# A change to a kernel

A Trainium2 kernel in raw Bass. Each change is traced through the code before it is run; then its result is given, and at the end why.

## The inputs

From the reference program:

~~~python
D_MODEL = 1024
BATCH = 1
SEQ = 512
DEPTH = 2
GRID_W = 64
CTX_LEN = 256
N_HEADS = 8
QK_NOPE = 64
QK_ROPE = 32
V_HEAD = 64
Q_LORA = 384
KV_LORA = 256
W_ATTN_IN = Q_LORA + KV_LORA + QK_ROPE
ATTN_SCALE = 1.0 / math.sqrt(QK_NOPE + QK_ROPE)
Q_BLOCK = 128
ROPE_THETA = 10000.0
FOURIER_GROUPS = 6
FOURIER_GROUP_W = 64
W_FOURIER = FOURIER_GROUPS * FOURIER_GROUP_W
SSM_GROUP_W = 16
SSM_GROUPS = 24
SSM_STATE = 64
W_SSM = SSM_GROUPS * SSM_GROUP_W
W_IN = W_ATTN_IN + W_FOURIER + W_SSM
N_BRANCH = 3
D_FF = 4 * D_MODEL
EPS = 1e-6
kernel_name = "hybrid_mla_fnet_s5_prefix_block"
~~~

The reference program's inputs, by name, type and shape:

~~~text
x: float32 [1, 512, 1024]
c: float32 [1, 1024]
ctx: float32 [1, 256, 1024]
c_ctx: float32 [1024]
ada_w: float32 [2, 1024, 6144]
ada_b: float32 [2, 6144]
ln1: float32 [2, 1024]
ln2: float32 [2, 1024]
w_in: float32 [2, 1024, 1440]
q_norm: float32 [2, 384]
w_uq: float32 [2, 384, 768]
kv_norm: float32 [2, 256]
w_ukv: float32 [2, 256, 1024]
ssm_a_re: float32 [2, 2, 24, 64]
ssm_a_im: float32 [2, 2, 24, 64]
ssm_log_step: float32 [2, 2, 24]
ssm_b_re: float32 [2, 2, 24, 64, 16]
ssm_b_im: float32 [2, 2, 24, 64, 16]
ssm_c_re: float32 [2, 2, 24, 16, 64]
ssm_c_im: float32 [2, 2, 24, 16, 64]
ssm_d: float32 [2, 384]
w_glu: float32 [2, 384, 384]
b_glu: float32 [2, 384]
w_br_attn: float32 [2, 512, 1024]
w_br_fourier: float32 [2, 384, 1024]
w_br_ssm: float32 [2, 384, 1024]
w_gate: float32 [2, 1024, 3072]
b_gate: float32 [2, 3072]
w_out: float32 [2, 1024, 1024]
w_mlp1: float32 [2, 1024, 4096]
w_mlp2: float32 [2, 4096, 1024]
final_norm: float32 [1024]
~~~

## The kernel

This version passes the check below. Parts that the changes do not touch are left out, as marked.

~~~python
from contextlib import ExitStack
import numpy as np
import concourse.bass as bass
from concourse import mybir
F32 = mybir.dt.float32
F32R = mybir.dt.float32r
ALU = mybir.AluOpType
ACT = mybir.ActivationFunctionType
AXX = mybir.AxisListType.X
P = 128
D = 1024
KD = D // P
LAT, CTX = 512, 256
TOK = LAT + CTX
DEPTH = 2
# ... lines 16 to 31 left out
FOLD_ROWS = ((0, 96), (96, FOLDS))
# ... lines 33 to 42 left out
ENDS = (2, 5, 9)
# ... lines 44 to 46 left out
    before, between = 16, 5 - (l == 0)
# ... lines 48 to 51 left out
RAW_SLOTS, W_SLOTS = 2, 4
ADA_TILES = 48
ADA_BLOCKS = ADA_TILES // 8
ADA_FIRST, ADA_MIXER = 2, ADA_BLOCKS - 1
# ... lines 56 to 62 left out
def dot_plan():
    items, c, t, free = [], None, 0, 0
    for col, layer, first, n, start in DOT_KINDS:
# ... lines 66 to 69 left out
        for a in range(first, first + n):
# ... lines 71 to 75 left out
DOT_ITEMS = dot_plan()
# ... lines 77 to 84 left out
FIRST_GATE = (1, 3)
KEY_SUMS = (3, 0)
def gate_tile(k):
    return GATES + k
# ... lines 89 to 95 stand in the diff
             (((0, 1), (1, 1), (2, 1), (0, 0)), ((1, 0), (2, 0), (0, 1), (1, 1))))
EARLY = tuple(np.cumsum([0, 2 * KD, 4 * GROUPS, DEPTH * ADA_TILES, DEPTH * 2 * KD, P]).tolist())
class Signal:
    def __init__(self, sem, book):
        self.sem, self.book, self.new = sem, book, {}
        self.n, self.body, self.first = 0, None, 0
    def mark(self, key, by=1):
        self.n += by
        self.new[key] = (self.n, self.body)
        return by
    def at(self, key, turn=0):
        n, body = self.book.get(key, (1, None))
        if body is not None:
            n = turn * self.book["loop", body] + n
        return n
    def start_loop(self, name):
        self.body, self.first = name, self.n
    def end_loop(self, turns):
        k = self.n - self.first
# ... lines 115 to 117 left out
def build(nc, A, out, book):
    ctx = ExitStack()
    with ctx:
        BASE = 1152
        EXTRA, CONST = BASE, BASE + 15744
        RING = CONST + 8640
        HREG = RING + (RAW_SLOTS + 2 * W_SLOTS) * KD * P * 4
        REST = HREG + 2 * KD * TOK * 4
        def at(name, off, shape, dt=F32):
            return nc.alloc_sbuf_tensor_at(name, shape, dt, offset=off)
        place = [CONST]
        def const(name, shape):
            t = at(name, place[0], shape)
            n = 4
            for s in shape[1:]:
                n *= s
            place[0] += -(-n // 32) * 32
            assert place[0] <= RING
            return t
        early = const("early", [P, EARLY[-1]])
# ... lines 138 to 142 left out
        ada_b = part(2).rearrange("p (l t) -> p l t", l=DEPTH)
        ln = part(3).rearrange("p (l w k) -> p l w k", l=DEPTH, w=2)
        ident = part(4)
        ones = const("ones", [P, P])
        rope = const("rope", [P, TOK])
        ada = const("ada", [P, DEPTH, ADA_TILES, 2])
        gain = const("gain", [P, DEPTH, 2, KD, 2])
        fnorm = const("fnorm", [P, KD])
        qkn = const("qkn", [P, DEPTH, KQ + KKV])
        b_gate = const("b_gate", [P, DEPTH, 3 * KD])
        b_glu = const("b_glu", [P, DEPTH, 3])
        ssm_d = const("ssm_d", [P, DEPTH, 3])
        svec = const("svec", [P, KD, 32])
        eps_col = const("eps_col", [P, 1])
        a8 = const("a8", [P, DEPTH, 2, 2, GROUPS])
        nmx = const("nmx", [P, 4])
# ... lines 159 to 164 stand in the diff
        hh = at("hh", HREG, [P, KD, TOK], F32R)
        hl = at("hl", HREG + KD * TOK * 4, [P, KD, TOK], F32R)
        def rest(name, off, shape, dt=F32):
            return at(name, REST + off, shape, dt)
# ... lines 169 to 176 left out
        gl = (at("gl0", EXTRA, [P, 3, TOK]), at("gl1", HREG + 36864, [P, 3, TOK]))
# ... lines 178 to 237 left out
        s5 = [Tables(), Tables()]
# ... lines 239 to 243 left out
        L0.b_in = rest("b_in0", 16896, [P, 2, GROUPS, GP])
# ... lines 245 to 254 left out
        L1.b_in = rest("b_in1", W + 5120, [P, 2, GROUPS, GP])
# ... lines 256 to 259 left out
        L1.c_in = rest("c_in1", W + 15360, [P, 2, GROUPS, GP])
        L1.bbz = rest("bbz1", W + 18432, [P, 2, 2, GROUPS, GP])
        L1.vsb = rest("vsb1", W + 24576, [P, 2, 15 * GP])
# ... lines 263 to 270 stand in the diff
        dot_w = [at(f"dot_w{j}", EXTRA + 4096 * j, [P, D]) for j in range(DOT_SLOTS)]
        rows_first = rest("rows_first", 7168, [P, 2, 256])
        rows_mixer = at("rows_mixer", EXTRA + 12288, [P, 256])
        ps = ctx.enter_context(nc.psum_tensor("ps", [P, 4, 1024], F32))
# ... lines 275 to 290 left out
        ada_used = signal("ada_used")
        ada_row = signal("ada_row")
        ada_turned = signal("ada_turned")
        ada_ready = signal("ada_ready")
# ... lines 295 to 298 left out
        ones_ready = signal("ones_ready")
        ada_full = [signal(f"ada_full{u}") for u in range(16)]
# ... lines 301 to 304 left out
        prep_loaded = signal("prep_loaded")
# ... lines 306 to 324 left out
        hi_ready = signal("hi_ready")
        lo_ready = signal("lo_ready")
# ... lines 327 to 424 left out
        def high_step(pe, p, w, k, n):
            for ww in (whi, wlo):
                for h, a, b in halves_of(n):
                    pe.matmul(bank(p, h, a, b), ww[:, w % W_SLOTS, k * P:(k + 1) * P], hh[:, k, a:b],
                              start=(k == 0 and ww is whi), stop=False)
        def low_step(pe, p, w, k, n):
            for h, a, b in halves_of(n):
                ins = pe.matmul(bank(p, h, a, b), whi[:, w % W_SLOTS, k * P:(k + 1) * P], hl[:, k, a:b],
                                start=False, stop=(k == KD - 1))
            return ins
# ... lines 435 to 513 left out
        def pe_start(pe, key, n, w):
            pe.wait_ge(x_add.sem, x_add.at(added(key, KD - 2, 1)))
            for h in range(2):
                a, b = h * (n // 2), (h + 1) * (n // 2)
                for k in range(KD):
                    pe.wait_ge(hi_ready.sem, hi_ready.at((*key, k, h)))
# ... lines 520 to 525 left out
                    pe.wait_ge(lo_ready.sem, lo_ready.at((*key, k, h)))
# ... lines 527 to 535 left out
        def pe_first_sums(pe):
            key = (0, 1)
            pe.wait_ge(sq_used.sem, sq_used.at((key, KD - 1)))
            for b in range(TOK // P):
                ins = pe.matmul(ps[:, 3, 2 * b:2 * b + 2], sqa[:, b * P:b * P + P], ones[:, 0:2],
                                start=True, stop=True, skip_group_check=True)
            ins.then_inc(sq_summed.sem, sq_summed.mark(key))
        def pe_first_spread(pe):
# ... lines 544 to 565 stand in the diff
            w, slot = ada_slot(s)
            pe.wait_ge(ada_full[slot].sem, ada_full[slot].at(s))
            for j in range(4):
                ins = pe.matmul(sums[32 * j:32 * j + 32], svec[:, u, :], w[:, 256 * j:256 * j + 256],
                                start=(u == 0), stop=(u == 7))
            ins.then_inc(ada_used.sem, ada_used.mark(s))
        def pe_turn(pe, i):
            _, rows, o = ada_home(i)
            o = o.rearrange("p (q j c) -> p q j c", q=2, c=2)
            pe.wait_ge(ada_row.sem, ada_row.at(i))
            for q in range(2):
                ins = pe.matmul(o[:, q], rows[:, q * P:(q + 1) * P], pick, start=True, stop=True, skip_group_check=True)
            ins.then_inc(ada_turned.sem, ada_turned.mark(i))
        def act_rows(act, i):
            sums, rows, _ = ada_home(i)
            act.wait_ge(ada_used.sem, ada_used.at(8 * i + 7))
            if i in ADA_AFTER:
                act.wait_ge(ada_turned.sem, ada_turned.at(ADA_AFTER[i]))
            act.copy(rows, sums).then_inc(ada_row.sem, ada_row.mark(i))
        def dve_ada(dve, i):
            l, b = divmod(i, ADA_BLOCKS)
            o = ada_home(i)[2].rearrange("p (q j c) -> p q j c", q=2, c=2)
            dve.wait_ge(ada_turned.sem, ada_turned.at(i))
            dve.tensor_tensor(ada[:, l, 8 * b:8 * b + 8, :].rearrange("p (j q) c -> p q j c", q=2), o,
                              ada_b[:, l, 8 * b:8 * b + 8].rearrange("p (j q) -> p q j", q=2).unsqueeze(3).to_broadcast(
                                  [P, 2, 4, 2]), ALU.add).then_inc(ada_ready.sem, ada_ready.mark(i))
            dve.wait_ge(ada_ready.sem, ada_ready.at(i))
        def act_vector(act, i):
            _, c, t = DOT_ITEMS[i]
# ... lines 595 to 600 left out
        def dve_dot(dve, i):
            _, c, t, l, at_ = DOT_ITEMS[i]
# ... lines 603 to 606 left out
            dve.scalar_tensor_tensor(w[:, :], w[:, :], 1.0, ps[:, 2, :], ALU.mult, ALU.mult,
                                     accum_out=ada[:, l, at_, c:c + 1]).then_inc(dot_used.sem, dot_used.mark(i))
            if l == 0 and c and at_ % 2:
                dve.wait_ge(dot_used.sem, dot_used.at(i))
                dve.tensor_tensor(ada[:, 0, at_ - 1:at_ + 1, :], ada[:, 0, at_ - 1:at_ + 1, :],
                                  ada_b[:, 0, at_ - 1:at_ + 1].unsqueeze(2).to_broadcast([P, 2, 2]), ALU.add).then_inc(
                                      ada_ready.sem, ada_ready.mark(("row", at_)))
        def dve_dots_done(dve):
            dve.wait_ge(dot_used.sem, dot_used.at(len(DOT_ITEMS) - 1))
            two = 2 * KD
            dve.tensor_tensor(ada[:, 1, 0:two, :], ada[:, 1, 0:two, :],
                              ada_b[:, 1, 0:two].unsqueeze(2).to_broadcast([P, two, 2]), ALU.add)
# ... lines 619 to 626 stand in the diff
            dve.scalar_tensor_tensor(gain[:, l, w, k0:k1, 0:n], ada[:, l, r0:r0 + k1 - k0, 0:n], 1.0,
                                     ln[:, l, w, k0:k1].unsqueeze(2).to_broadcast([P, k1 - k0, n]),
# ... lines 629 to 644 stand in the diff
        def half_bank(l, h):
            return ps[:, 3, 512 * (h % 2):512 * (h % 2) + 512]
        def kernel_bank(l, c):
            return ps[:, 3, 512:752] if l else ps[:, 2 if c < 2 else 3, 512 * (c % 2):512 * (c % 2) + 240]
        def pe_half(pe, l, h):
# ... lines 650 to 653 left out
            for j in range(2):
                for ri in range(2):
                    ins = pe.transpose(half_bank(l, h)[:, (2 * j + ri) * P:(2 * j + ri + 1) * P],
                                       s5[l].bin[c % len(s5[l].bin)][:, ri, 2 * (h % 2) + j].rearrange("p s q -> p (s q)"), ident[:, :])
            ins.then_inc(prep_pe.sem, prep_pe.mark((l, "bin", h)))
        def pe_kernels(pe, l, c):
# ... lines 660 to 664 left out
            o, cz = kernel_bank(l, c), s5[l].cz[c % len(s5[l].cz)]
# ... lines 666 to 672 left out
        def act_half(act, l, h):
# ... lines 674 to 681 left out
            act.copy(o.rearrange("p g r s -> p (g r s)"), half_bank(l, h)).then_inc(
# ... lines 683 to 687 left out
        def act_kernels(act, l, c):
# ... lines 689 to 692 left out
            act.copy(s5[l].vsb[:, u, :], kernel_bank(l, c)).then_inc(prep_act.sem, prep_act.mark((l, "v", c)))
        def store_outputs(sp, l, c):
            u = c % len(s5[l].cz)
            sp.wait_ge(prep_dve.sem, prep_dve.at((l, "out", c)))
            sp.dma_start(cout_d[l].rearrange("p (r g s) -> p r g s", r=2, g=GROUPS)[:, :, SG * c:SG * c + SG, :],
                         s5[l].cz[u][:, :, :, 1:CH + 1, :].rearrange("p r g a b -> p r g (a b)")).then_inc(
# ... lines 699 to 713 left out
        def step_sizes(act, l):
            if l:
                act.wait_ge(prep_loaded.sem, prep_loaded.at(l))
# ... lines 717 to 727 left out
        def pe_layer(pe, l):
# ... lines 729 to 735 left out
            def first_tiles(tiles, k):
                pe.wait_ge(hi_ready.sem, hi_ready.at((l, 1, k)))
                for i in tiles:
                    high_step(pe, i, t0 + i, k, TOK)
                pe.wait_ge(lo_ready.sem, lo_ready.at((l, 1, k)))
                for i in tiles:
                    ins = low_step(pe, i, t0 + i, k, TOK)
                    if k == KD - 1:
                        ins.then_inc(w_used.sem, w_used.mark(t0 + i))
# ... lines 745 to 769 left out
            if l == 0:
                for i in range(2):
                    wait_w(pe, i)
                    for h, a, b in halves_of(TOK):
                        pe.wait_ge(hi_ready.sem, hi_ready.at((0, 1, 0) if h else "piece"))
                        for ww in (whi, wlo):
                            pe.matmul(bank(i, h, a, b), ww[:, i, 0:P], hh[:, 0, a:b], start=(ww is whi), stop=False)
# ... lines 777 to 799 stand in the diff
                tile(4, 1)
                pe.wait_ge(in_dve.sem, in_dve.at((0, 2)))
                tile(5, 2)
# ... lines 803 to 871 left out
            pe.wait_ge(ones_ready.sem, ones_ready.at(("rounded", l)))
# ... lines 873 to 943 left out
            order = slots(l)
            for s, (what, k) in enumerate(order):
                p = TURN[s % 4]
                if s < 4:
                    if p in FOLD_BANK[l]:
                        pe.wait_ge(fr_evac.sem, fr_evac.at((l, FOLD_BANK[l].index(p))))
                    elif l and p == FIRST_GATE[1]:
                        pe.wait_ge(g_ready.sem, g_ready.at((l, 0)))
                elif order[s - 4][0] == "gate":
                    pe.wait_ge(g_ready.sem, g_ready.at((l, order[s - 4][1])))
                elif order[s - 4][0] == "y":
                    pe.wait_ge(y_evac.sem, y_evac.at((l, order[s - 4][1])))
                elif order[s - 4][0] == "glu":
                    pe.wait_ge(glu_sig.sem, glu_sig.at((l, order[s - 4][1])))
# ... lines 958 to 981 left out
            def branch(seq):
# ... lines 983 to 995 left out
                first = ENDS[j] + 1 - len(xs)
# ... lines 997 to 1143 left out
        block = ctx.enter_context(nc.Block())
        @block.tensor
        def _(pe):
# ... lines 1147 to 1156 stand in the diff
            pe_sums(pe, (DEPTH, 1), LAT, 1)
            pe_spread(pe, (DEPTH, 1), LAT, 1)
        w_main = A["w_main"]
        n_all = DEPTH * N_TILES
# ... lines 1161 to 1167 stand in the diff
                    sp.wait_ge(w_split.sem, 2 * (t - RAW_SLOTS + 1))
                sp.dma_start(raw[:, t % RAW_SLOTS, :], w_main[t]).then_inc(raw_full[t % RAW_SLOTS].sem, 16)
            def load_dot(i):
                u, item = i % DOT_SLOTS, DOT_ITEMS[i]
                if item[0] == "vector":
                    v = A["c_rows"][item[1]]
                    src = bass.AP(v.tensor, v.offset, [(0, P), (1, D)])
                else:
                    src = A["ada_dot"][ROW5_FIRST + item[4] - ROW5 if item[3] == 0 else item[4]]
                sp.dma_start(dot_w[u][:], src).then_inc(dot_full[u].sem, dot_full[u].mark(i, 16))
# ... lines 1178 to 1194 stand in the diff
                    (store_outputs if what == "out" else store_kernels)(sp, 0, c)
                for c in range(S5_PARTS):
                    if t == MLP + OUT_TABLES[c] + TABLE_LAG + 6:
                        store_outputs(sp, 1, c)
                        store_kernels(sp, 1, c)
                if t == BRANCHES + RAW_SLOTS - 1:
# ... lines 1201 to 1203 left out
                    for step in range(8 * ADA_FIRST, 8 * ADA_MIXER):
                        if step >= 8 * ADA_FIRST + 3:
                            sp.wait_ge(ada_used.sem, ada_used.at(step - 3))
                        load_ada(step)
# ... lines 1208 to 1227 left out
        def _(pool):
            def split(t0, u, i):
# ... lines 1230 to 1237 left out
                pool.tensor_scalar(whi[:, u, :], raw[:, u % 2, :], 1.0, 0.0, ALU.mult, ALU.add).then_inc(
# ... lines 1239 to 1257 left out
        def act_first_root(act):
            act.wait_ge(sq_summed.sem, sq_summed.at((0, 1)))
            act.activation(root[:, :], ps[:, 3, 0:TOK // 64], ACT.Sqrt, bias=eps_col[:, 0:1],
                           scale=1.0 / D).then_inc(rms_ready.sem, rms_ready.mark((0, 1)))
        def act_root(act, key, n, h):
            act.wait_ge(sq_summed.sem, sq_summed.at((key, h)))
            act.activation(root_h[:, h, 0:n // 128], norm_bank(n, h)[:, 0:n // 128], ACT.Sqrt, bias=eps_col[:, 0:1],
                           scale=1.0 / D).then_inc(rms_ready.sem, rms_ready.mark((key, h)))
# ... lines 1266 to 1288 left out
        def act_hi_half(act, key, n, k, h):
# ... lines 1290 to 1292 left out
            for _, a, b, s in half_spans(n)[h]:
                c = a - h * (n // 2)
                ins = act.activation(hh[:, k, a:b], nt_home(key, n, k, h)[:, c:c + b - a], ACT.Identity,
                                     bias=ada[:, l, at_, s:s + 1])
            ins.then_inc(hi_ready.sem, hi_ready.mark((*key, k, h)))
        def act_hi(act, l, w, n, k):
            at_ = ada_tile(0 if w == 1 else 3, k)
            pieces = (l, w, k) == (0, 1, 0)
            act.wait_ge(nt_ready.sem, nt_ready.at("piece" if pieces else (l, w, k)))
            for s, (a, b) in enumerate(spans(n)):
                if pieces and s:
                    act.wait_ge(nt_ready.sem, nt_ready.at((l, w, k)))
                ins = act.activation(hh[:, k, a:b], nt[:, k % 2, a:b], ACT.Identity, bias=ada[:, l, at_, s:s + 1])
                if pieces and s == 0:
                    ins.then_inc(hi_ready.sem, hi_ready.mark("piece"))
            ins.then_inc(hi_ready.sem, hi_ready.mark((l, w, k)))
# ... lines 1309 to 1320 stand in the diff
                load_c(act, 0)
            else:
                act_norm(act, (1, 1), TOK)
            if l == 0:
                act.wait_ge(lo_ready.sem, lo_ready.at((0, 1, KD - 1)))
            else:
                act.wait_ge(lo_ready.sem, lo_ready.at((1, 1, KD - 1, 1)))
# ... lines 1328 to 1334 left out
            def evacuate(i, dst, p):
                act.wait_ge(w_used.sem, w_used.at(l * N_TILES + i))
                m = TOK if i < 6 else n
                act.copy(halved(dst[:, 0:m], m), pair(p, m)).then_inc(in_act.sem, in_act.mark((l, i)))
# ... lines 1339 to 1360 left out
            def shared_key():
                act.wait_ge(w_used.sem, w_used.at(l * N_TILES + 5))
                act.copy(halved(kk[64:128, 1, :], TOK), pair(2, TOK, 64, P)).then_inc(in_act.sem, in_act.mark((l, 5)))
# ... lines 1364 to 1372 left out
            def load_transforms():
                for dst, src in ((dft_l, "dft_l"), (dft_c, "dft_c"), (c64, "c64")):
                    act.dma_start(dst[:], A[src]).then_inc(dft_in.sem, dft_in.mark(l, 16))
# ... lines 1376 to 1452 left out
            for b in range(n // P):
# ... lines 1454 to 1459 left out
                act.copy(o, v[:, :, :, TWINS:TWINS + ALONE]).then_inc(fr_pq.sem, fr_pq.mark((l, b)))
# ... lines 1461 to 1494 left out
            def states_late():
                act.wait_ge(scan.sem, scan.at((l, NC - 1)))
                act.copy(o[0:64, SCAN_EARLY - NCC:NCL], v[0:64, SCAN_EARLY:NC]).then_inc(
# ... lines 1498 to 1500 left out
                act.dma_start(wglu[:].rearrange("p k m -> p (k m)"), A["w_glu"][l]).then_inc(
# ... lines 1502 to 1516 left out
            def copy_keys(h2, j, p=2):
                act.wait_ge(k_done.sem, k_done.at((l, h2)))
                act.copy(kkh[0:64, j, :], ps[64 * j:64 * j + 64, p, 0:TOK]).then_inc(k_hi.sem, k_hi.mark((l, h2, j)))
            def copy_query(h2, j, p):
                act.wait_ge(ropes.sem, ropes.at(("q", l, h2, j)))
                act.copy(qqh[:, j, 0:n], ps[:, p, 0:n]).then_inc(q_hi.sem, q_hi.mark((l, h2, j)))
            order = slots(l)
            y0, glu0 = order.index(("y", 0)), order.index(("glu", 0))
            for s, (what, k) in enumerate(order):
# ... lines 1526 to 1536 left out
                elif what == "gate":
# ... lines 1538 to 1543 left out
                    if s == glu0 - 2:
                        for i in range(3):
                            gelu_y(i)
                        act.dma_start(vws[0][:], A["w_v"][l, 0]).then_inc(vw_in[0].sem, vw_in[0].mark((l, 0), 16))
                elif what == "glu":
# ... lines 1549 to 1553 left out
                    if k == 2:
                        for q, hi, src, kts, m in ((1, zkvh, zkv, KKV, TOK), (0, zqh, zq, KQ, n)):
                            act.wait_ge(sn_scale.sem, sn_scale.at((l, q)))
                            for i in range(kts):
                                act.copy(hi[:, i, 0:m], src[:, i, 0:m]).then_inc(z_hi.sem, z_hi.mark((l, q, i)))
# ... lines 1559 to 1572 left out
            for h2 in range(4):
                if h2 < 3:
                    if h2:
                        act.wait_ge(v_done.sem, v_done.at((l, h2 - 1)))
                    act.dma_start(vws[(h2 + 1) % 2][:], A["w_v"][l, h2 + 1]).then_inc(
# ... lines 1578 to 1589 left out
                act.copy(vv[:].rearrange("p b v -> p (b v)"), ps[:, 3 if h2 else VALUES_PAIR[l], 0:TOK]).then_inc(
                    v_act.sem, v_act.mark((l, h2)))
                for u, (j, b) in enumerate(units):
                    if u + 1 < len(units):
                        exponent(u + 1)
                    if h2 == 1 and u < 6:
# ... lines 1596 to 1598 left out
                        act.copy(hi[:, u % 3, 0:n], src[:, u % 3, 0:n]).then_inc(os_hi.sem, os_hi.mark((l, u)))
# ... lines 1600 to 1605 left out
                    k0 = 0 if b < 4 else 4
                    act.copy(pts[pt_slot(l, h2, g)][:, j, k0:6, q0:q0 + P],
                                              ps[:, 2, k0 * P:TOK].rearrange("p (k q) -> p k q", q=P)).then_inc(
# ... lines 1609 to 1613 left out
                if h2 == 3:
                    act.wait_ge(pv_done.sem, pv_done.at((l, 3, groups - 2)))
                    load_gates(1)
                    if l == 0:
                        act.wait_ge(ada_turned.sem, ada_turned.at(ADA_MIXER - 1))
# ... lines 1619 to 1625 left out
                act.copy(oah[:, h2, 0:n], ps[:, 3, 0:n]).then_inc(oh_ready.sem, oh_ready.mark((l, h2)))
            act.wait_ge(oh_ready.sem, oh_ready.at((l, 3)))
            act.dma_start(x[:, :, :], A["x_t"] if l == 0 else x_d).then_inc(x_in.sem, x_in.mark(("out", l), 16))
# ... lines 1629 to 1635 left out
            act.wait_ge(lo_ready.sem, lo_ready.at((l, 2, KD - 1, 1)))
# ... lines 1637 to 1665 left out
        def load_ab(act, l):
            act.dma_start(s5[l].abuf[:, 0:3, :], A["ssm_a"][l]).then_inc(prep_loaded.sem, prep_loaded.mark((l, "a"), 16))
            act.dma_start(s5[l].b_in[:], A["ssm_b"][l]).then_inc(prep_loaded.sem, prep_loaded.mark(l, 16))
        def load_c(act, l):
            act.dma_start(s5[l].c_in[:], A["ssm_c"][l]).then_inc(prep_c_loaded.sem, prep_c_loaded.mark(l, 16))
        @block.scalar
        def _(act):
            act.dma_start(early[:], A["early"]).then_inc(early_in.sem, early_in.mark(0, 16))
            act.wait_ge(ones_ready.sem, ones_ready.at(1))
            act.activation(sm[:, 0:1], eps_col[:, 0:1], ACT.Silu).then_inc(silu_ready.sem, silu_ready.mark("table"))
            act.wait_ge(early_in.sem, early_in.at(0))
            act.activation(svec[:, :, 0:2], cvec, ACT.Silu).then_inc(silu_ready.sem, silu_ready.mark(0))
# ... lines 1678 to 1687 stand in the diff
            for k in range(1, KD, 2):
                act.wait_ge(fin_ready.sem, fin_ready.at((k, 1)))
                act.dma_start(out[:, k, LAT // 2:], xo[:, k, LAT // 2:]).then_inc(odd_stored.sem, odd_stored.mark(k, 16))
            act.wait_ge(odd_stored.sem, odd_stored.at(KD - 1))
        def add_squares(dve, key, k, n, h=None):
# ... lines 1693 to 1696 left out
            if k:
                dve.tensor_tensor(sqa[:, a:b], sqt[:, 0, a:b] if k == 1 else sqa[:, a:b], sqt[:, k % 2, a:b],
                                  ALU.add).then_inc(sq_used.sem, sq_used.mark((key, k) if h is None else (key, k, h)))
        def first_invert(dve):
# ... lines 1701 to 1705 left out
            dve.tensor_tensor(diag[:, :].rearrange("p (b t) -> p b t", t=P), ident[:, :].unsqueeze(1).to_broadcast(shape),
                              root[:, 0:TOK // 64:2].unsqueeze(2).to_broadcast(shape), ALU.mult).then_inc(
# ... lines 1708 to 1717 left out
        def normalised(dve, key, n, k, h):
# ... lines 1719 to 1726 left out
            if k >= 2:
                dve.wait_ge(lo_ready.sem, lo_ready.at((*key, k - 2, h)))
# ... lines 1729 to 1736 left out
        def low_half(dve, key, n, k, h):
# ... lines 1738 to 1740 left out
            dve.wait_ge(hi_ready.sem, hi_ready.at((*key, k, h)))
# ... lines 1742 to 1746 left out
            ins.then_inc(lo_ready.sem, lo_ready.mark((*key, k, h)))
        def residual_half(dve, key, n, k, h, w):
# ... lines 1749 to 1752 left out
            l, row = (key[0], 2) if key[1] == 2 else (key[0] - 1, 5)
# ... lines 1754 to 1784 left out
        def dve_norm(dve, l, w, n, first=0, last=KD):
            def lo(k):
                dve.wait_ge(hi_ready.sem, hi_ready.at((l, w, k)))
                at_ = ada_tile(0 if w == 1 else 3, k)
                for s, (a, b) in enumerate(spans(n)):
                    ins = dve.scalar_tensor_tensor(hl[:, k, a:b], nt[:, k % 2, a:b], ada[:, l, at_, s:s + 1],
                                                   hh[:, k, a:b].bitcast(F32), ALU.add, ALU.subtract)
                ins.then_inc(lo_ready.sem, lo_ready.mark((l, w, k)))
            dve.wait_ge(rstd_spread.sem, rstd_spread.at((l, w)))
            for k in range(first, last):
                if k >= 2:
                    dve.wait_ge(lo_ready.sem, lo_ready.at((l, w, k - 2)))
                for s, (a, b) in enumerate(spans(n)):
                    ins = dve.scalar_tensor_tensor(nt[:, k % 2, a:b], x[:, k, a:b], gain[:, l, w - 1, k, s:s + 1],
                                                   ps[:, 3, a:b], ALU.mult, ALU.mult)
                    if (l, w, k, s) == (0, 1, 0, 0):
                        ins.then_inc(nt_ready.sem, nt_ready.mark("piece"))
                ins.then_inc(nt_ready.sem, nt_ready.mark((l, w, k)))
                if k > first:
                    lo(k - 1)
            lo(last - 1)
        def rotate(dve, src, part, second, n, key):
# ... lines 1807 to 1811 left out
            dve.tensor_tensor(part[64:96, 0:n], second[64:96, 0:n], part[64:96, 0:n], ALU.add).then_inc(
                ropes.sem, ropes.mark((*key, 2)))
        def dve_layer(dve, l):
            n, ncl = (TOK, NC) if l == 0 else (LAT, NCL)
            order = slots(l)
            def inputs(i):
                dve.wait_ge(w_used.sem, w_used.at(l * N_TILES + i))
                dve.tensor_copy(zs[:, i, :, :].rearrange("p s (h c) -> p s h c", h=2),
# ... lines 1820 to 1831 stand in the diff
                for i in range(3):
                    inputs(i)
                table_rows(dve, 0)
# ... lines 1835 to 1837 left out
                dve.tensor_scalar(b_gate[:], b_gate[:], 0.5, None, ALU.mult).then_inc(
                    ada_ready.sem, ada_ready.mark("gate"))
# ... lines 1840 to 1842 left out
                dve.tensor_copy(ones_r[:], ones[:]).then_inc(ones_ready.sem, ones_ready.mark(("rounded", 0)))
                dve.wait_ge(c_stored[0].sem, c_stored[0].at((0, 3)))
            else:
                for i in range(3):
                    inputs(i)
                dve.tensor_copy(ones_r[:], ones[:]).then_inc(ones_ready.sem, ones_ready.mark(("rounded", 1)))
# ... lines 1849 to 1853 left out
            def scale(q, src, rs, kts, m):
                if q == 0:
                    dve.tensor_scalar(qkn[:, l, 0:KQ], qkn[:, l, 0:KQ], SCALE, None, ALU.mult).then_inc(
                        rstd_ready.sem, rstd_ready.mark((l, "gain")))
                    dve.wait_ge(rstd_ready.sem, rstd_ready.at((l, "gain")))
# ... lines 1859 to 1881 left out
            def steps_apart(first, last):
                for c in range(first, last):
# ... lines 1884 to 1887 left out
                    dve.tensor_tensor(ss[:, c + 1], ss[:, c + 1], turned[:, 0], ALU.add).then_inc(
                        scan.sem, scan.mark((l, c, "sum")))
                    dve.wait_ge(scan.sem, scan.at((l, c, "sum")))
                    dve.tensor_tensor(ss[:, c + 1], ss[:, c + 1], turned[:, 1, ::-1, :], ALU.add).then_inc(
                        scan.sem, scan.mark((l, c)))
            def steps(first, last):
# ... lines 1894 to 1896 left out
                for c in range(first, last):
# ... lines 1898 to 1901 left out
                    dve.tensor_tensor(terms[:, 0], terms[:, 0], terms[:, 1, ::-1, :], ALU.add).then_inc(
                        scan.sem, scan.mark((l, c, "sum")))
                    dve.wait_ge(scan.sem, scan.at((l, c, "sum")))
                    dve.tensor_tensor(ss[:, c + 1], ss[:, c + 1], terms[:, 0], ALU.add).then_inc(
# ... lines 1906 to 1911 left out
            def fold(u):
                rows = FOLD_ROWS[u][1] - FOLD_ROWS[u][0]
# ... lines 1914 to 1967 left out
            for i in range(3):
                dve.wait_ge(y_in[i].sem, y_in[i].at(l))
                y = yp[:, i, 0:n].rearrange("p (s c) -> p s c", s=CH)
                dve.scalar_tensor_tensor(y, zs[:, i, :, 0:ncl], ssm_d[:, l, i:i + 1], y, ALU.mult, ALU.add).then_inc(
# ... lines 1972 to 2068 left out
            for m in range(KD):
                dve.wait_ge(gl_in[m % 2].sem, gl_in[m % 2].at((l, m)))
                for j in range(3):
# ... lines 2072 to 2076 left out
                    dve.scalar_tensor_tensor(halved((acc, tmp, tmp)[j][:, 0:n], n), halved(gl[m % 2][:, j, 0:n], n), 1.0,
                                             pair(3 * m + j, n), ALU.add, ALU.mult).then_inc(
                                                 br_dve.sem, br_dve.mark((l, m, j)))
                    if j == 1:
                        dve.wait_ge(br_dve.sem, br_dve.at((l, m, 1)))
                        dve.tensor_tensor(acc[:, 0:n], acc[:, 0:n], tmp[:, 0:n], ALU.add).then_inc(
# ... lines 2083 to 2085 left out
                    if j == 2:
                        dve.wait_ge(br_dve.sem, br_dve.at((l, m, 2)))
                        dve.tensor_tensor(mf[:, m % 2, 0:n], acc[:, 0:n], tmp[:, 0:n], ALU.add).then_inc(
# ... lines 2089 to 2104 left out
            dve.wait_ge(lo_ready.sem, lo_ready.at((l, 2, KD - 1, 1)))
            base = l * N_TILES + MLP
            for t in range(QUARTERS * 16 - 4):
# ... lines 2108 to 2119 left out
                else:
                    m -= KD
                    dve.wait_ge(w_used.sem, w_used.at(base + t))
                    if l == 0 and q == 0 and m % 2 == 0:
                        dve.wait_ge(ada_ready.sem, ada_ready.at(("row", ROW5 + m + 1)))
# ... lines 2125 to 2149 left out
            do(dve, dve.tensor_tensor(o, a, b, op), key or ("step", steps_done[0]))
# ... lines 2151 to 2156 left out
            do(dve, dve.scalar_tensor_tensor(o, a, c, b, op1, op2), key or ("step", steps_done[0]))
# ... lines 2158 to 2167 left out
        def coefficients(dve, l):
            a_re, a_im, dt_, dr, th, r, t = (small(l, i) for i in (0, 1, 3, 4, 5, 7, 11))
            if l:
                dve.wait_ge(prep_loaded.sem, prep_loaded.at(l))
# ... lines 2172 to 2202 left out
        def doubled(dve, l, by):
            pw8, (t1, t2) = s5[l].pw8, s5[l].t_in
            src, dst, f = pw8[:, 1:1 + by], pw8[:, 1 + by:1 + 2 * by], pw8[:, by]
            br, bi = (f[:, c].unsqueeze(1).to_broadcast([P, by, GROUPS]) for c in range(2))
            ta, tb = (v[:, 0:by * GROUPS].rearrange("p (a b) -> p a b", b=GROUPS) for v in (t1, t2))
            cmul(dve, dst[:, :, 0], dst[:, :, 1], src[:, :, 0], src[:, :, 1], br, bi, ta, tb, False, (l, "power", by))
# ... lines 2209 to 2228 left out
        def input_weights(dve, l):
            b_in, bb, (t1, t2) = s5[l].b_in, s5[l].bbz[:, 1], s5[l].t_in
            dve.wait_ge(prep_loaded.sem, prep_loaded.at(l))
# ... lines 2232 to 2254 left out
        def input_tables(dve, l, c):
            turns = len(s5[l].bin)
            if c >= turns:
                dve.wait_ge(prep_pe.sem, prep_pe.at((l, "bin", 2 * (c - turns) + 1)))
            wide(dve, s5[l].bbz[:, 1], s5[l].p_in, SG * c, CH, s5[l].bin[c % turns], s5[l].t_in, False, (l, "bin", c))
        def output_tables(dve, l, c):
            turns = len(s5[l].cz)
# ... lines 2262 to 2269 left out
            wide(dve, s5[l].c_in, s5[l].p_out, SG * c, CH + 2, s5[l].cz[u], s5[l].t_out, True, (l, "out", c))
        @block.vector
        def _(dve):
            dve.memset(svec[:], 0.0).then_inc(ones_ready.sem, ones_ready.mark("svec"))
            dve.memset(ones[:], 1.0).then_inc(ones_ready.sem, ones_ready.mark(0))
# ... lines 2275 to 2289 stand in the diff
            book[s.name] = s.new
def lay_out(inp):
    f = np.ascontiguousarray
    a = {k: np.asarray(v) for k, v in inp.items()}
    L = DEPTH
    rows = np.concatenate([a["x"][0], a["ctx"][0]], 0)
    t = {"x_t": f(rows.T.reshape(KD, P, TOK).transpose(1, 0, 2))}
    def tiles(w):
        k, m = w.shape
        return w.reshape(k // P, P, m // P, P).transpose(2, 1, 0, 3).reshape(m // P, P, k)
# ... lines 2300 to 2307 stand in the diff
    t["fnorm"] = f(cols(a["final_norm"]))
    t["qkn"] = f(np.concatenate([cols(a["q_norm"]), cols(a["kv_norm"])], -1))
    t["b_gate"] = f(cols(a["b_gate"]))
# ... lines 2311 to 2318 left out
    for l in range(L):
# ... lines 2320 to 2322 left out
        kr = np.concatenate([kr, kr[:, swap]], 1)
        f0, s0 = r0 + ROPE, r0 + ROPE + 384
        w = np.concatenate([w[:, s0:], w[:, QL:r0], kr, kr, w[:, :QL], w[:, f0:s0]], 1)
# ... lines 2326 to 2362 left out
        np.eye(P, dtype=np.float32))], 1))
# ... lines 2364 to 2390 left out
    for _ in range(2):
# ... lines 2392 to 2398 left out
~~~

## The check

Each version is built for the chip and then run in the instruction-level simulator with its race detector on. The run must end, and the outputs must be finite and agree with the reference within bounds. A version can fail by a data race, a semaphore race, a deadlock, NaN or inf, wrong values, a read of memory that it has not written, or a refusal by the build. The simulator fills memory that was never written with NaN and refuses most reads of bytes that still belong to an earlier tile.

## Change 1, to the kernel above

~~~diff
--- before.py
+++ after.py
@@ -89,7 +89,7 @@
 def pair_tile(h2):
     return GATES + N_GATES + h2
 def ada_tile(row, k):
-    return (k // 4) * 8 + 4 * row + k % 4 if row < 2 else row * KD + k
+    return (k // 2) * 4 + 2 * row + k % 2 if row < 2 else row * KD + k
 FULL = 4
 SUMS_AT, SPREAD_AT = 2, 4
 END_BANKS = ((((2, 0), (2, 1), (1, 0), (1, 1)), ((0, 0), (0, 1), (2, 0), (2, 1))),
@@ -159,6 +159,7 @@
         sm = const("sm", [P, 4])
         rsm = const("rsm", [P, 4])
         root_h = const("root_h", [P, 2, 6])
+        pick_two = const("pick_two", [P, 2, 2])
         raw = at("raw", RING, [P, RAW_SLOTS, KD * P])
         whi = at("whi", RING + RAW_SLOTS * 4096, [P, W_SLOTS, KD * P], F32R)
         wlo = at("wlo", RING + (RAW_SLOTS + W_SLOTS) * 4096, [P, W_SLOTS, KD * P], F32R)
@@ -263,8 +264,8 @@
         L1.p_out = at("p_out1", EXTRA + 8192, [P, CH + 2, 2, GROUPS])
         L1.p_in = at("p_in1", EXTRA + 10112, [P, CH, 2, GROUPS])
         binT = at("binT", EXTRA + 11648, [P, SG, 2, P])
-        first_at = ([HREG + 4096 * j for j in (0, 1, 2, 6, 7, 8)] + [REST + 89088, REST + 93184]
-                    + [HREG + 4096 * j for j in (3, 4, 5, 9, 10, 11)] + [REST + 105472, REST + 109568])
+        first_at = ([HREG + 4096 * j for j in (0, 1, 6, 7, 2, 8)] + [REST + 89088, REST + 93184]
+                    + [HREG + 4096 * j for j in (3, 4, 9, 10, 5, 11)] + [REST + 105472, REST + 109568])
         ada_first = [at(f"ada_first{j}", o, [P, D]) for j, o in enumerate(first_at)]
         ada_mixer = [at(f"ada_mixer{j}", o, [P, D]) for j, o in enumerate(
             [EXTRA + 4096 * j for j in range(3)])]
@@ -544,22 +545,51 @@
             key = (0, 1)
             pe.wait_ge(diag_ready.sem, diag_ready.at(key))
             pe.matmul(ps[:, 3, 0:512], ones[:, :], diag[:, 0:512], start=True, stop=True)
-            pe_ada(pe, 6)
-            pe_ada(pe, 7)
             pe.matmul(ps[:, 3, 512:TOK], ones[:, :], diag[:, 512:TOK], start=True, stop=True).then_inc(
                 rstd_spread.sem, rstd_spread.mark(key))
-            pe_turn(pe, 0)
         pick = ident[:, :].rearrange("p (j s) -> p j s", s=32)[:, :, 0:2]
         def ada_home(i):
-            if i < ADA_FIRST:
-                o = ps[:, 2, 512 * i:512 * i + 512]
-                return o[:, 0:256], rows_first[:, i], o[:, 256:272]
             return ps[:, 3, 768:1024], rows_mixer[:, :], ps[:, 3, 768:784]
         def ada_slot(s):
-            if s < 8 * ADA_FIRST:
-                return ada_first[s], s
             s -= 8 * ADA_FIRST
             return ada_mixer[s % 3], s % 3
+        def first_home(i):
+            o = ps[:, 2, 512 * (i % 2):512 * (i % 2) + 512]
+            return o[:, 0:256], rows_first[:, i % 2], o[:, 256:264].rearrange("p (q j c) -> p q j c", q=2, c=2)
+        def pe_first(pe, s):
+            i, u = divmod(s, 4)
+            sums = first_home(i)[0]
+            if u == 0 and i >= 2:
+                pe.wait_ge(ada_row.sem, ada_row.at(("first", i - 2)))
+                pe.wait_ge(ada_ready.sem, ada_ready.at(("gain", 0, 0, 2 * (i - 2))))
+            pe.wait_ge(ada_full[s].sem, ada_full[s].at(s))
+            for k in range(2):
+                for j in range(2):
+                    r = 32 * (2 * k + j)
+                    ins = pe.matmul(sums[r:r + 32], svec[:, 2 * u + k, :], ada_first[s][:, 512 * k + 256 * j:512 * k + 256 * j + 256],
+                                    start=(u == 0), stop=(u == 3))
+            ins.then_inc(ada_used.sem, ada_used.mark(("first", s)))
+        def pe_first_turn(pe, i):
+            _, rows, o = first_home(i)
+            if i == 0:
+                pe.wait_ge(ones_ready.sem, ones_ready.at("pick"))
+            pe.wait_ge(ada_row.sem, ada_row.at(("first", i)))
+            for q in range(2):
+                ins = pe.matmul(o[:, q], rows[:, q * P:(q + 1) * P], pick_two[:, :, :], start=True, stop=True, skip_group_check=True)
+            ins.then_inc(ada_turned.sem, ada_turned.mark(("first", i)))
+        def act_first_rows(act, i):
+            sums, rows, _ = first_home(i)
+            act.wait_ge(ada_used.sem, ada_used.at(("first", 4 * i + 3)))
+            if i >= 2:
+                act.wait_ge(ada_turned.sem, ada_turned.at(("first", i - 2)))
+            act.copy(rows, sums).then_inc(ada_row.sem, ada_row.mark(("first", i)))
+        def dve_first(dve, i):
+            o = first_home(i)[2]
+            dve.wait_ge(ada_turned.sem, ada_turned.at(("first", i)))
+            dve.tensor_tensor(ada[:, 0, 4 * i:4 * i + 4, :].rearrange("p (j q) c -> p q j c", q=2), o,
+                              ada_b[:, 0, 4 * i:4 * i + 4].rearrange("p (j q) -> p q j", q=2).unsqueeze(3).to_broadcast(
+                                  [P, 2, 2, 2]), ALU.add).then_inc(ada_ready.sem, ada_ready.mark(("first", i)))
+            dve.wait_ge(ada_ready.sem, ada_ready.at(("first", i)))
         def pe_ada(pe, s):
             i, u = divmod(s, 8)
             sums = ada_home(i)[0]
@@ -619,8 +649,9 @@
             dve.tensor_tensor(ada[:, 1, two:, 0], ada[:, 1, two:, 0], ada_b[:, 1, two:], ALU.add).then_inc(
                 ada_ready.sem, ada_ready.mark("dots"))
             dve.wait_ge(ada_ready.sem, ada_ready.at("dots"))
+            for k in range(0, KD, 2):
+                dve_gain(dve, 1, 0, k, k + 2, 2)
             for k in (0, KD // 2):
-                dve_gain(dve, 1, 0, k, k + KD // 2, 2)
                 dve_gain(dve, 1, 1, k, k + KD // 2, 1)
         def dve_gain(dve, l, w, k0, k1, n):
             r0 = ada_tile((1, 4)[w], k0)
@@ -629,16 +660,16 @@
                                      ALU.add, ALU.mult).then_inc(ada_ready.sem, ada_ready.mark(("gain", l, w, k0)))
             dve.wait_ge(ada_ready.sem, ada_ready.at(("gain", l, w, k0)))
         def first_gain_constant(dve, i):
-            k0 = 4 * i
-            dve.scalar_tensor_tensor(gain[:, 0, 0, k0:k0 + 4], ada_b[:, 0, 8 * i + 4:8 * i + 8].unsqueeze(2).to_broadcast([P, 4, 2]),
-                                     1.0, ln[:, 0, 0, k0:k0 + 4].unsqueeze(2).to_broadcast([P, 4, 2]),
+            k0 = 2 * i
+            dve.scalar_tensor_tensor(gain[:, 0, 0, k0:k0 + 2], ada_b[:, 0, 4 * i + 2:4 * i + 4].unsqueeze(2).to_broadcast([P, 2, 2]),
+                                     1.0, ln[:, 0, 0, k0:k0 + 2].unsqueeze(2).to_broadcast([P, 2, 2]),
                                      ALU.add, ALU.mult).then_inc(ada_ready.sem, ada_ready.mark(("constant", i)))
         def first_gain(dve, i):
-            k0 = 4 * i
-            o = ada_home(i)[2].rearrange("p (q j c) -> p q j c", q=2, c=2)[:, :, 2:4]
-            g = gain[:, 0, 0, k0:k0 + 4, :].rearrange("p (j q) c -> p q j c", q=2)
-            dve.tensor_tensor(o, o, ln[:, 0, 0, k0:k0 + 4].rearrange("p (j q) -> p q j", q=2).unsqueeze(3).to_broadcast(
-                [P, 2, 2, 2]), ALU.mult).then_inc(ada_ready.sem, ada_ready.mark(("scaled", i)))
+            k0 = 2 * i
+            o = first_home(i)[2][:, :, 1]
+            g = gain[:, 0, 0, k0:k0 + 2, :]
+            dve.tensor_tensor(o, o, ln[:, 0, 0, k0:k0 + 2].unsqueeze(2).to_broadcast([P, 2, 2]), ALU.mult).then_inc(
+                ada_ready.sem, ada_ready.mark(("scaled", i)))
             dve.wait_ge(ada_ready.sem, ada_ready.at(("scaled", i)))
             dve.tensor_tensor(g, o, g, ALU.add).then_inc(ada_ready.sem, ada_ready.mark(("gain", 0, 0, k0)))
             dve.wait_ge(ada_ready.sem, ada_ready.at(("gain", 0, 0, k0)))
@@ -777,23 +808,25 @@
                 pe.wait_ge(lo_ready.sem, lo_ready.at((0, 1, 0)))
                 for i in range(2):
                     low_step(pe, i, i, 0, TOK)
-                for k, steps in ((0, range(8, 11)), (1, range(11, 13)), (2, range(13, 16))):
-                    if k:
-                        first_tiles(range(2), k)
-                    for s in steps:
-                        pe_ada(pe, s)
-                pe.wait_ge(hi_ready.sem, hi_ready.at((0, 1, 3)))
-                for i in range(2):
-                    high_step(pe, i, i, 3, TOK)
-                pe_turn(pe, 1)
-                pe.wait_ge(lo_ready.sem, lo_ready.at((0, 1, 3)))
-                for i in range(2):
-                    low_step(pe, i, i, 3, TOK)
+                for s in (4, 5):
+                    pe_first(pe, s)
+                first_tiles(range(2), 1)
+                for i in (1, 2):
+                    for s in range(4 * i + 2, 4 * i + 4):
+                        pe_first(pe, s)
+                    pe_first_turn(pe, i)
+                    first_tiles(range(2), 2 * i)
+                    for s in range(4 * i + 4, 4 * i + 6):
+                        pe_first(pe, s)
+                    first_tiles(range(2), 2 * i + 1)
+                for s in range(14, 16):
+                    pe_first(pe, s)
+                pe_first_turn(pe, 3)
                 wait_w(pe, 2)
-                pe.wait_ge(ada_ready.sem, ada_ready.at(("gain", 0, 0, 4)))
-                for k in range(4):
+                pe.wait_ge(ada_ready.sem, ada_ready.at(("gain", 0, 0, 6)))
+                for k in range(6):
                     first_tiles((2,), k)
-                for k in range(4, KD):
+                for k in range(6, KD):
                     first_tiles(range(3), k)
                 tile(3, 3)
                 pe.wait_ge(in_dve.sem, in_dve.at((0, 1)))
@@ -1147,10 +1180,11 @@
             pe.wait_ge(ones_ready.sem, ones_ready.at(1))
             pe.wait_ge(silu_ready.sem, silu_ready.at(0))
             for s in range(2):
-                pe_ada(pe, s)
+                pe_first(pe, s)
             pe_first_sums(pe)
-            for s in range(2, 6):
-                pe_ada(pe, s)
+            for s in range(2, 4):
+                pe_first(pe, s)
+            pe_first_turn(pe, 0)
             pe_first_spread(pe)
             for l in range(DEPTH):
                 pe_layer(pe, l)
@@ -1161,7 +1195,10 @@
         @block.sync
         def _(sp):
             def load_ada(step):
-                w, slot = ada_slot(step)
+                if step < 8 * ADA_FIRST:
+                    w, slot = ada_first[step], step
+                else:
+                    w, slot = ada_slot(step)
                 sp.dma_start(w[:], A["ada_w"][step]).then_inc(ada_full[slot].sem, ada_full[slot].mark(step, 16))
             def load_w(t):
                 if t >= RAW_SLOTS:
@@ -1178,17 +1215,10 @@
             for j in range(4):
                 sp.dma_start(x[:, 2 * j:2 * j + 2, :], A["x_t"][:, 2 * j:2 * j + 2, :]).then_inc(
                     x_part[j].sem, x_part[j].mark(0, 16))
-            for step in range(2):
+            for step in range(2 * KD):
                 load_ada(step)
-            load_w(0)
-            for step in range(2, KD):
-                load_ada(step)
-            load_w(1)
-            for step in range(KD, KD + 4):
-                load_ada(step)
-            load_w(2)
-            for step in range(KD + 4, 2 * KD):
-                load_ada(step)
+                if step in (1, 3, 11):
+                    load_w((1, 3, 11).index(step))
             for t in range(3, n_all):
                 load_w(t)
                 for what, c in FIRST_STORES.get(t, ()):
@@ -1309,12 +1339,13 @@
         def act_layer(act, l):
             n, ncl = (TOK, NC) if l == 0 else (LAT, NCL)
             if l == 0:
-                for k in range(KD // 2):
-                    act_hi(act, 0, 1, TOK, k)
-                act.dma_start(s5[0].b_in[:], A["ssm_b"][0]).then_inc(prep_loaded.sem, prep_loaded.mark(0, 16))
-                act_rows(act, 1)
-                for k in range(KD // 2, KD):
-                    act_hi(act, 0, 1, TOK, k)
+                for i in range(4):
+                    if i:
+                        act_first_rows(act, i)
+                    if i == 2:
+                        act.dma_start(s5[0].b_in[:], A["ssm_b"][0]).then_inc(prep_loaded.sem, prep_loaded.mark(0, 16))
+                    for k in range(2 * i, 2 * i + 2):
+                        act_hi(act, 0, 1, TOK, k)
                 for dst, name in ((b_gate, "b_gate"), (qkn, "qkn"), (b_glu, "b_glu"), (ssm_d, "ssm_d"),
                                   (fnorm, "fnorm"), (rope, "rope")):
                     act.dma_start(dst[:], A[name]).then_inc(consts_in.sem, consts_in.mark(0, 16))
@@ -1678,10 +1709,10 @@
             for k in range(KD):
                 act_square(act, (0, 1), TOK, k)
             act_first_root(act)
+            act_first_rows(act, 0)
             step_sizes(act, 0)
             magnitudes(act, 0)
             sines(act, 0)
-            act_rows(act, 0)
             for l in range(DEPTH):
                 act_layer(act, l)
             act_norm(act, (DEPTH, 1), LAT)
@@ -1820,12 +1851,13 @@
                                 pair(i, TOK).rearrange("p h (c s) -> p s h c", s=CH)).then_inc(
                     in_dve.sem, in_dve.mark((l, i)))
             if l == 0:
-                dve_norm(dve, 0, 1, TOK, 0, KD // 2)
-                doubled(dve, 0, 1)
-                doubled(dve, 0, 2)
-                dve_ada(dve, 1)
-                first_gain(dve, 1)
-                dve_norm(dve, 0, 1, TOK, KD // 2, KD)
+                for i in range(4):
+                    if i:
+                        dve_first(dve, i)
+                        first_gain(dve, i)
+                    dve_norm(dve, 0, 1, TOK, 2 * i, 2 * i + 2)
+                    if i in (0, 1):
+                        doubled(dve, 0, i + 1)
                 doubled(dve, 0, 4)
                 inverses(dve, 0)
                 input_weights(dve, 0)
@@ -2275,15 +2307,17 @@
             dve.memset(eps_col[:], EPS).then_inc(ones_ready.sem, ones_ready.mark(1))
             dve.wait_ge(ones_ready.sem, ones_ready.at(1))
             dve.wait_ge(early_in.sem, early_in.at(0))
-            for i in range(2):
+            for i in range(4):
                 first_gain_constant(dve, i)
+            dve.tensor_tensor(pick_two[:, :, :], pick[:, 0:2], pick[:, 2:4], ALU.add).then_inc(
+                ones_ready.sem, ones_ready.mark("pick"))
             for k in range(1, KD):
                 add_squares(dve, (0, 1), k, TOK)
             first_invert(dve)
+            dve_first(dve, 0)
+            first_gain(dve, 0)
             coefficients(dve, 0)
             transition(dve, 0)
-            dve_ada(dve, 0)
-            first_gain(dve, 0)
             for l in range(DEPTH):
                 dve_layer(dve, l)
         for s in signals:
@@ -2300,8 +2334,9 @@
     def cols(v):
         return np.moveaxis(v.reshape(*v.shape[:-1], -1, P), -1, 0)
     order = np.argsort([ada_tile(r, k) for r in range(6) for k in range(KD)])
-    aw = a["ada_w"].reshape(L, KD, P, ADA_TILES, P)[:, :, :, order].reshape(L, KD, P, ADA_BLOCKS, D)
-    t["ada_w"] = f(aw[0].transpose(2, 0, 1, 3).reshape(ADA_TILES, P, D))
+    aw = a["ada_w"][0].reshape(KD, P, ADA_TILES, P)[:, :, order].reshape(KD, P, ADA_BLOCKS, D)
+    first = aw[:, :, :ADA_FIRST].reshape(KD // 2, 2, P, 4, D // 2).transpose(3, 0, 2, 1, 4).reshape(4 * KD // 2, P, D)
+    t["ada_w"] = f(np.concatenate([first, aw[:, :, ADA_FIRST:].transpose(2, 0, 1, 3).reshape(-1, P, D)]))
     dots = [a["ada_w"][l].T.reshape(ADA_TILES, P, D)[order] for l in range(L)]
     t["ada_dot"] = f(np.concatenate([dots[1], dots[0][ROW5:]]))
     t["c_rows"] = f(np.stack([a["c"][0], a["c_ctx"]]))
~~~

### Trace

1. Hunks in order.
- `ada_tile` regroups rows 0 and 1 into blocks of four tiles.
- `pick_two` [P,2,2] joins the constants.
- `first_at` permutes the 16 `ada_first` buffers.
- `pe_first_spread` loses two `pe_ada` calls and `pe_turn`. `first_home`, `pe_first`, `pe_first_turn`, `act_first_rows` and `dve_first` are added over `ps[:, 2, ...]`, `rows_first`, `ada_used`, `ada_row`, `ada_turned`, `ada_ready`.
- `dve_dots_done` makes layer-1 gains by twos; `first_gain_constant` and `first_gain` work on two k.
- `pe_layer`, the PE prologue, the SP loads, `act_layer`, the ACT prologue, `dve_layer` and the DVE prologue are reordered.
- `lay_out` repacks `ada_w`.

2. Space for `pick_two`. With GROUPS = 24, KQ = 3, KKV = 2: early 1472, ones 512, rope 3072, ada 768, gain 256, fnorm 32, qkn 64, b_gate 192, b_glu 32, ssm_d 32, svec 1024, eps 32, a8 768, nmx 32, sm 32, rsm 32, root_h 64. That is 8416. `pick_two` is 16 bytes, rounded to 32, giving 8448 against 8640. `assert place[0] <= RING` holds by 192 bytes for the printed allocations; lines 138 to 142 are not printed.

3. Tile numbering. `(k // 2) * 4 + 2 * row + k % 2`: row 0 gives 0,1,4,5,8,9,12,13; row 1 gives 2,3,6,7,10,11,14,15. It is a permutation of 0..15, and `order` by `argsort` follows it. Layer 1: `dve_gain(dve, 1, 0, k, k + 2, 2)` starts at `ada_tile(1, k)`, so k=6 reads tiles 14 and 15. Four tiles would no longer be contiguous, and the call was cut to two. For w=1, row 4 stays `row * KD + k`.

4. Does the host packing match `pe_first`? `aw[:, :, :2]` is (8, P, 2, 1024), reshaped to (4, 2, P, 4, 512) and transposed to (i, u, P, k, 512). Step s = 4i+u holds chunk 2u+k in columns 512k..512k+511. The matmul takes `svec[:, 2 * u + k, :]` and columns `512 * k + 256 * j`: s=0 uses chunks 0,1, s=6 chunks 4,5, s=15 chunks 6,7. The remainder gives 4·8 = 32 steps, 48 in total, so steps from 16 keep their form.

5. The two chunks land in different quadrants, r = 32(2k+j); are they ever added? `pick[p, j, c]` is one at p = 32j+c, so `pick[:, 0:2] + pick[:, 2:4]` is one at 32j+c and 64+32j+c. The turn computes rows.T @ pick_two, which sums both. Output (q, j, c) belongs to tile 4i+2j+q, and `"p (j q) c -> p q j c"` stores it there. `first_gain` uses `[:, :, 1]`, shape [P, q, c], which is row 1 at k = 2i+q. The shapes agree.

6. Accumulation bits. Each of the four outputs of a step owns a whole quadrant of one bank, and `start=(u == 0)` occurs once per quadrant. By the Trainium skill's PSUM page, a first matmul clears bits only in the bank and the quadrants it writes, so the groups are independent. The turn writes 256:264 with start in the same bank, after u=3 and after `ada_row`; its two q outputs accumulate nothing. Output starts 0, 32, 64 and 96 are legal, and `sums` has all 128 partitions written for the ACT copy.

7. Reuse of a pair-2 bank. i=2 returns to bank half 0. At s=8, PE waits for `ada_row` ("first", 0) and ("gain", 0, 0, 0); the latter follows both DVE reads and the in-place write of o. At s=12 it waits for row 1 and gain 2. `rows_first[:, 0]` is rewritten by ACT at i=2 after `ada_turned` ("first", 0). Tile 2 takes both halves only after ("gain", 0, 0, 6). DVE works in one half while PE fills the other, so no collision appears.

8. Are weight buffers overwritten before PE reads them? hh[:, k] is HREG+3072k; hl starts at HREG+24576, which is j=6.
- Group 0 (s 0-3): j 0,1,6,7. hh k=0,1 covers bytes 0..6144, within j 0,1; hl within 6,7.
- Group 1 (s 4-7): j 2, 8 and two in REST. hh k=2,3 covers 6144..12288, j 1,2; hl j 7,8.
- Group 2 (s 8-11): j 3,4,9,10. k=4,5 covers 12288..18432, j 3,4.
- Group 3: j 5,11 and two in REST. k=6,7 covers 18432..24576, j 4,5.

In each case `act_hi` waits on `nt_ready`, which follows the gain, the turn, the row copy and `ada_used` of step 4i+3. The chain closes all HREG overlaps.

9. The REST buffers: s=6,7 (REST+89088, +93184) now live until after tiles k=1, past nt for k=0,1 and perhaps past `doubled(0, 1)`. s=14,15 also live later. `rows_first[:, 0]` is written earlier, and its slots live longer. The places of nt, pw8, diag and x are left out, so nothing printed shows an overlap, nor excludes one.

10. Deadlock on the first trips. PE: s 0,1, sums, s 2,3, turn 0, which waits for ACT row 0. ACT issues root, whose input is already summed by PE, then row 0, which needs step 3. Both are available. The spread needs `first_invert`, which DVE issues before `dve_first(dve, 0)`. No cycle. Moving `coefficients` later only delays it; ACT has issued row 0 before `step_sizes`.

11. Middle and last trips. PE after low k=0: s 4,5, tiles k=1 (lo(1) comes from `dve_norm` 0..2), s 6,7, turn 1. ACT is at `act_first_rows(act, 1)` after `act_hi` 1, needing step 7. DVE `dve_first(1)` then runs and feeds nt 2,3. After turn 1: tiles 2, s 8,9, tiles 3; at i=2: s 10,11, turn 2, tiles 4, s 12,13, tiles 5. Last: s 14,15, turn 3, with ACT having passed `act_hi` 5, gain 6, then tile 2 for k 0..5 and three tiles for 6,7. `w_used` is marked once per tile at k=7.

12. nt reuse: each `dve_norm` call waits `lo_ready` k-2 for k>=2, so k=2 waits lo(0), and it ends with `lo(last - 1)`. Splitting in four keeps this.

13. Same-engine hazards and `pick_two`. Does DVE read stale data? `dve_first` ends in a wait; `first_gain` waits on ("scaled", i), a later count on the DVE-only `ada_ready`, which also covers `constant`; the gain is then waited for. `pick_two` reads `ident` after `early_in`, and PE waits `ones_ready.at("pick")` before its first use. Both inputs and outputs start at partition 0.

14. SP and counts. `load_w` is called after steps 1, 3, 11 as t=0,1,2; t=2 waits `w_split` >= 2, met by t=0. Buffer s keeps `ada_full[s]`. `ada_used` gives 16 "first" marks and then keys from 16, so `step - 3` starts at an existing key. An unknown key would fall back to 1 in `at`; `ADA_AFTER` is left out, and no printed wait uses a removed key. The `b_in0` load still follows `act_hi` 0..3.

15. Weighing. Arithmetic, packing, bank reuse, HREG lifetimes and wait order all close. The riskiest new access is ACT's write of hh k=2,3 over `ada_first` buffers, closed by `act.wait_ge(ada_used.sem, ada_used.at(("first", 4 * i + 3)))` through turn, gain and `nt_ready`. The residual risk is a race in REST, where the layout is unprinted. The forecast is a pass.

Verdict before the run: it passes the check (chance of passing: 79 in 100).

### Result

The version passed the check. It also gave the right result on a Trainium2 chip.

## Why change 1 passed

A near version failed with a data race:

~~~text
RaceCondition: Single-core race (core 0)
WRITE(hl_71) without proper synchronization with prior op READ(ada_first4_188) which is PE instruction #39, but this WRITE is only synchronized with PE instructions through #26.
Prior Instruction I-266 :  PE Matmult wait:S[ada_full4]>=16 out=[dt.float32@ps_set+2560:[[4096, 32], [1, 256]]] in=[dt.float32@ada_first4_188_set:[[1024, 128], [1, 256]], dt.float32@svec_59_set:[[256, 128], [1, 32]]] start_tensor_calc=True stop_tensor_calc=False tile_size=(128, 32) tile_position=(0, 0) 
[cut]
~~~

From that version to this one:

~~~diff
--- before.py
+++ after.py
@@ -265,6 +265,6 @@
         L1.p_in = at("p_in1", EXTRA + 10112, [P, CH, 2, GROUPS])
         binT = at("binT", EXTRA + 11648, [P, SG, 2, P])
-        first_at = ([HREG + 4096 * j for j in (0, 1, 2, 6, 7, 8)] + [REST + 89088, REST + 93184]
-                    + [HREG + 4096 * j for j in (3, 4, 5, 9, 10, 11)] + [REST + 105472, REST + 109568])
+        first_at = ([HREG + 4096 * j for j in (0, 1, 6, 7, 2, 8)] + [REST + 89088, REST + 93184]
+                    + [HREG + 4096 * j for j in (3, 4, 9, 10, 5, 11)] + [REST + 105472, REST + 109568])
         ada_first = [at(f"ada_first{j}", o, [P, D]) for j, o in enumerate(first_at)]
         ada_mixer = [at(f"ada_mixer{j}", o, [P, D]) for j, o in enumerate(
~~~

The place most likely to break is the reuse of the `hh`/`hl` region that holds the early `ada_first` buffers, because PE now reads steps 4 to 15 between column tiles. The rule comes from the code: a group's buffers may overlap only `hh`/`hl` columns whose writes follow that group's turn.

The near version put `ada_first4` at `HREG + 4096 * 7`, bytes 28672 to 32768. `hl` starts at 24576, so its k=1 column is 27648 to 30720. DVE writes it in `dve_norm(dve, 0, 1, TOK, 2 * i, 2 * i + 2)` at i=0, before `dve_first(dve, 1)`. Nothing makes it wait for step 4. The message names exactly this pair: a WRITE of `hl` against PE #39 reading `ada_first4`, synchronized only through #26. Its output at `ps_set+2560` is 2·1024+512, the second half of pair 2, group 1.

The order `(0, 1, 6, 7, 2, 8)` puts step 4 at 8192 to 12288 (`hh` k=2,3) and step 5 at 32768 to 36864 (`hl` k=2,3). Those writes follow `ada_used` of step 7, the row copy, turn 1, gain and `nt_ready`. By layout, step 12 in the near version (`HREG + 4096 * 10`, 40960 to 45056) also met `hl` k=5 (39936 to 43008). That pair is not run.

The trace in hindsight. The forecast was right. Step 8 decided it: its byte ranges recount correctly, and the chain it gives through `ada_used`, turn, gain and `nt_ready` is the one whose absence the near version's message shows. Step 15 names the `hh` k=2,3 write as the riskiest; the pair that raced was the neighbouring `hl` k=1, whose range step 8 also covers ("hl within 6,7"). Step 9 rested on left-out placements in REST, and steps 2 and 14 left lines 138 to 142 and `ADA_AFTER` open; the build and the race-detector pass settle these for the simulator, and the correct chip result agrees.

To carry over. When weight loads are regrouped so that they are read later, while their buffers are overlaid by output columns, list for each group the byte range of every buffer and check that each column written before that group's last read lies outside it.
